# HGRN2 chunk scan: how the masked decay-level products are combined before the output matmul

A Trainium2 kernel in raw Bass, reviewed for correctness before it was run.

## The reference

~~~python
import math
import jax, jax.numpy as jnp
from jax import lax
import numpy as np
D_MODEL = 1024
BATCH = 1
SEQ = 512
DEPTH = 2
GRID_W = 64
CTX_LEN = 256
EPS = 1e-6
ROPE_THETA = 10000.0
Q_BLOCK = 128
MIX_HALF = D_MODEL // 2
HEAD_DIM = 64
GQA_Q_HEADS = MIX_HALF // HEAD_DIM
GQA_KV_HEADS = GQA_Q_HEADS // 4
GQA_IN = (GQA_Q_HEADS + 2 * GQA_KV_HEADS) * HEAD_DIM
HG_DK = 128
HG_DV = 128
HG_HEADS = MIX_HALF // HG_DV
HG_W = HG_HEADS * HG_DK
HG_IN = 5 * HG_W
GLA_CHUNK = 64
MLA_HEADS = MIX_HALF // HEAD_DIM
MLA_NOPE = 64
MLA_ROPE = 32
MLA_V = 64
MLA_Q_RANK = 384
MLA_KV_RANK = 256
MLA_IN = MLA_Q_RANK + MLA_KV_RANK + MLA_ROPE
S5_WIDTH = MIX_HALF
S5_GROUP = 16
S5_GROUPS = S5_WIDTH // S5_GROUP
S5_STATE = 64
EVEN_IN = GQA_IN + HG_IN
ODD_IN = MLA_IN + S5_WIDTH
MIX_OUT = 2 * MIX_HALF
PEER_HEADS = 8
PEER_KEYS = 128
N_EXPERTS = PEER_KEYS * PEER_KEYS
PEER_TOPK = 16
PEER_QDIM = 256
PEER_HALF = PEER_QDIM // 2
PEER_BLOCK = 128
N_EVEN = (DEPTH + 1) // 2
N_ODD = DEPTH // 2
kernel_name = 'hybrid_gqa_hgrn2_mla_s5_peer_dit'
def _rms_norm(x, g):
    xf = x.astype(jnp.float32)
    y = xf * lax.rsqrt(jnp.mean(xf * xf, axis=-1, keepdims=True) + EPS)
    return (y * g.astype(jnp.float32)).astype(x.dtype)
def _modulate(h, shift, scale):
    return h * (1.0 + scale) + shift
def _axial_angles(rows, rot_dim):
    axis_dim = rot_dim // 2
    inv = ROPE_THETA ** (-jnp.arange(0, axis_dim, 2, dtype=jnp.float32) / axis_dim)
    t = jnp.arange(rows * GRID_W)
    r = (t // GRID_W).astype(jnp.float32)
    col = (t % GRID_W).astype(jnp.float32)
    return r[:, None] * inv, col[:, None] * inv
def _rope_1d(x, ang):
    cos = jnp.cos(ang)[:, None, :]
    sin = jnp.sin(ang)[:, None, :]
    x1, x2 = jnp.split(x.astype(jnp.float32), 2, axis=-1)
    return jnp.concatenate([x1 * cos - x2 * sin, x1 * sin + x2 * cos], axis=-1).astype(x.dtype)
def _rope_2d(x, angs):
    xr, xc = jnp.split(x, 2, axis=-1)
    return jnp.concatenate([_rope_1d(xr, angs[0]), _rope_1d(xc, angs[1])], axis=-1)
def _attend(q, k, v):
    b, hk, g, t, dq = q.shape
    nb = t // Q_BLOCK
    qb = jnp.moveaxis(q.reshape(b, hk, g, nb, Q_BLOCK, dq), 3, 0)
    scale = dq ** -0.5
    def block(qi):
        s = jnp.einsum('bhgqd,bhkd->bhgqk', qi, k).astype(jnp.float32) * scale
        p = jax.nn.softmax(s, axis=-1).astype(v.dtype)
        return jnp.einsum('bhgqk,bhkd->bhgqd', p, v)
    o = lax.map(block, qb)
    return jnp.moveaxis(o, 0, 3).reshape(b, hk, g, t, v.shape[-1])
def _merge_heads(o):
    return o.transpose(0, 3, 1, 2, 4).reshape(o.shape[0], o.shape[3], -1)
def _gqa(pa, pc, qn_g, kn_g, angs, need_ctx):
    nq = GQA_Q_HEADS * HEAD_DIM
    nk = GQA_KV_HEADS * HEAD_DIM
    grp = GQA_Q_HEADS // GQA_KV_HEADS
    def parts(p):
        b_, t_ = p.shape[0], p.shape[1]
        q = _rms_norm(p[..., :nq].reshape(b_, t_, GQA_Q_HEADS, HEAD_DIM), qn_g)
        k = _rms_norm(p[..., nq:nq + nk].reshape(b_, t_, GQA_KV_HEADS, HEAD_DIM), kn_g)
        v = p[..., nq + nk:].reshape(b_, t_, GQA_KV_HEADS, HEAD_DIM)
        return q, k, v
    def qh(a):
        return a.reshape(a.shape[0], a.shape[1], GQA_KV_HEADS, grp, HEAD_DIM).transpose(0, 2, 3, 1, 4)
    def kh(a):
        return a.transpose(0, 2, 1, 3)
    q, k, v = parts(pa)
    qc, kc, vc = parts(pc)
    q = _rope_2d(q, angs)
    k = _rope_2d(k, angs)
    k_all = jnp.concatenate([kh(kc), kh(k)], axis=2)
    v_all = jnp.concatenate([kh(vc), kh(v)], axis=2)
    y = _merge_heads(_attend(qh(q), k_all, v_all))
    yc = _merge_heads(_attend(qh(qc), kh(kc), kh(vc))) if need_ctx else None
    return y, yc
def _gla_scan(q, k, v, logf, s0):
    q, k, v, logf = (a.astype(jnp.float32) for a in (q, k, v, logf))
    b, h, t, dk = q.shape
    n = t // GLA_CHUNK
    def chunks(a):
        return jnp.moveaxis(a.reshape(b, h, n, GLA_CHUNK, a.shape[-1]), 2, 0)
    lower = jnp.tril(jnp.ones((GLA_CHUNK, GLA_CHUNK), dtype=bool))[:, :, None]
    def step(state, blk):
        qc, kc, vc, lc = blk
        cum = jnp.cumsum(lc, axis=2)
        rel = cum[:, :, :, None, :] - cum[:, :, None, :, :]
        dec = jnp.exp(jnp.where(lower, rel, -jnp.inf))
        att = jnp.einsum('bhtc,bhtsc,bhsc->bhts', qc, dec, kc)
        out = (jnp.einsum('bhts,bhsv->bhtv', att, vc)
               + jnp.einsum('bhtc,bhcv->bhtv', qc * jnp.exp(cum), state))
        last = cum[:, :, -1:, :]
        state = (jnp.exp(last[:, :, 0, :, None]) * state
                 + jnp.einsum('bhsc,bhsv->bhcv', kc * jnp.exp(last - cum), vc))
        return state, out
    s_final, o = lax.scan(step, s0, (chunks(q), chunks(k), chunks(v), chunks(logf)))
    return jnp.moveaxis(o, 0, 2).reshape(b, h, t, v.shape[-1]), s_final
def _hgrn2(pa, pc, lb, onorm_g, need_ctx):
    def heads(a):
        return a.reshape(a.shape[0], a.shape[1], HG_HEADS, -1).transpose(0, 2, 1, 3)
    def parts(p):
        q = heads(p[..., :HG_W])
        fs = (heads(p[..., HG_W:2 * HG_W]), heads(p[..., 2 * HG_W:3 * HG_W]))
        i = heads(p[..., 3 * HG_W:4 * HG_W])
        g = p[..., 4 * HG_W:]
        return q, fs, i, g
    def gate(fraw, lbd):
        lbd = lbd[None, :, None, :]
        f = lbd + (1.0 - lbd) * jax.nn.sigmoid(fraw.astype(jnp.float32))
        return 1.0 - f, jnp.log(f)
    q, fs, i, g = parts(pa)
    qc, fcs, ic, gc = parts(pc)
    s_zero = jnp.zeros((pa.shape[0], HG_HEADS, HG_DK, HG_DV), jnp.float32)
    o = 0.0
    oc = 0.0
    for d in range(2):
        fl = (lambda a: jnp.flip(a, axis=2)) if d == 1 else (lambda a: a)
        kc_, lc_ = gate(fcs[d], lb[d])
        k_, l_ = gate(fs[d], lb[d])
        o_ctx, s_ctx = _gla_scan(fl(qc), fl(kc_), fl(ic), fl(lc_), s_zero)
        o_lat, _ = _gla_scan(fl(q), fl(k_), fl(i), fl(l_), s_ctx)
        o = o + fl(o_lat)
        if need_ctx:
            oc = oc + fl(o_ctx)
    def readout(o_, g_):
        o_ = _rms_norm(o_, onorm_g).transpose(0, 2, 1, 3)
        return o_.reshape(o_.shape[0], o_.shape[1], -1) * jax.nn.silu(g_)
    return readout(o, g), (readout(oc, gc) if need_ctx else None)
def _mla(pa, pc, qa_g, w_qup, kva_g, w_kvup, angs, need_ctx):
    r0 = MLA_Q_RANK
    r1 = MLA_Q_RANK + MLA_KV_RANK
    def parts(p, rotate):
        b_, t_ = p.shape[0], p.shape[1]
        q = (_rms_norm(p[..., :r0], qa_g) @ w_qup).reshape(b_, t_, MLA_HEADS, MLA_NOPE + MLA_ROPE)
        kv = (_rms_norm(p[..., r0:r1], kva_g) @ w_kvup).reshape(b_, t_, MLA_HEADS, MLA_NOPE + MLA_V)
        q_nope, q_rope = q[..., :MLA_NOPE], q[..., MLA_NOPE:]
        k_rope = p[..., r1:][:, :, None, :]
        if rotate:
            q_rope = _rope_2d(q_rope, angs)
            k_rope = _rope_2d(k_rope, angs)
        q = jnp.concatenate([q_nope, q_rope], axis=-1)
        k = jnp.concatenate([kv[..., :MLA_NOPE],
                             jnp.broadcast_to(k_rope, (b_, t_, MLA_HEADS, MLA_ROPE))], axis=-1)
        v = kv[..., MLA_NOPE:]
        return q.transpose(0, 2, 1, 3)[:, :, None], k.transpose(0, 2, 1, 3), v.transpose(0, 2, 1, 3)
    q, k, v = parts(pa, True)
    qc, kc, vc = parts(pc, False)
    k_all = jnp.concatenate([kc, k], axis=2)
    v_all = jnp.concatenate([vc, v], axis=2)
    y = _merge_heads(_attend(q, k_all, v_all))
    yc = _merge_heads(_attend(qc, kc, vc)) if need_ctx else None
    return y, yc
def _diag_scan(abar, bu, h0):
    bu = jnp.moveaxis(bu, 1, 0)
    if h0 is not None:
        bu = bu.at[0].add(abar * h0)
    a = jnp.broadcast_to(abar, (bu.shape[0], 1) + abar.shape)
    def combine(l, r):
        return l[0] * r[0], r[0] * l[1] + r[1]
    _, h = lax.associative_scan(combine, (a, bu))
    return jnp.moveaxis(h, 0, 1)
def _s5(ua, uc, a_re, a_im, log_dt, b_re, b_im, c_re, c_im, d_skip, w_glu, b_glu, need_ctx):
    f32 = jnp.float32
    def grp(u):
        return u.astype(f32).reshape(u.shape[0], u.shape[1], S5_GROUPS, S5_GROUP)
    u = grp(ua)
    ucg = grp(uc)
    dsk = d_skip.astype(f32).reshape(S5_GROUPS, S5_GROUP)
    y = dsk * u
    yc = dsk * ucg if need_ctx else None
    for d in range(2):
        fl = (lambda a: jnp.flip(a, axis=1)) if d == 1 else (lambda a: a)
        lam = lax.complex(a_re[d].astype(f32), a_im[d].astype(f32))
        dt = jnp.exp(log_dt[d].astype(f32))[:, None]
        abar = jnp.exp(lam * dt)
        bbar = ((abar - 1.0) / lam)[..., None] * lax.complex(b_re[d].astype(f32), b_im[d].astype(f32))
        cmat = lax.complex(c_re[d].astype(f32), c_im[d].astype(f32))
        h_ctx = _diag_scan(abar, jnp.einsum('btgc,gpc->btgp', fl(ucg), bbar), None)
        h_lat = _diag_scan(abar, jnp.einsum('btgc,gpc->btgp', fl(u), bbar), h_ctx[:, -1])
        y = y + fl(jnp.einsum('gcp,btgp->btgc', cmat, h_lat).real)
        if need_ctx:
            yc = yc + fl(jnp.einsum('gcp,btgp->btgc', cmat, h_ctx).real)
    def glu(y_):
        z = jax.nn.gelu(y_.reshape(y_.shape[0], y_.shape[1], S5_WIDTH), approximate=False)
        return z * jax.nn.sigmoid(z @ w_glu + b_glu)
    return glu(y), (glu(yc) if need_ctx else None)
def _peer(h, wq, keys, u_tab, v_tab):
    shp = h.shape
    blocks = h.reshape(-1, PEER_BLOCK, shp[-1])
    def block(hb):
        n = hb.shape[0]
        q = (hb @ wq).reshape(n, PEER_HEADS, 2, PEER_HALF)
        s = jnp.einsum('thpk,hpnk->thpn', q, keys).astype(jnp.float32)
        s1, i1 = lax.top_k(s[:, :, 0], PEER_TOPK)
        s2, i2 = lax.top_k(s[:, :, 1], PEER_TOPK)
        cand = (s1[..., :, None] + s2[..., None, :]).reshape(n, PEER_HEADS, PEER_TOPK * PEER_TOPK)
        cidx = (i1[..., :, None] * PEER_KEYS + i2[..., None, :]).reshape(n, PEER_HEADS, PEER_TOPK * PEER_TOPK)
        sc, pos = lax.top_k(cand, PEER_TOPK)
        eidx = jnp.take_along_axis(cidx, pos, axis=-1)
        gw = jax.nn.softmax(sc, axis=-1)
        a = jnp.einsum('thkd,td->thk', u_tab[eidx], hb)
        w = (jax.nn.gelu(a.astype(jnp.float32), approximate=False) * gw).astype(hb.dtype)
        return jnp.einsum('thk,thkd->td', w, v_tab[eidx])
    return lax.map(block, blocks).reshape(shp)
def setup_inputs(seed: int = 0) -> dict:
    key = jax.random.key(seed)
    ks = iter(jax.random.split(key, 48))
    f32 = jnp.float32
    def nrm(shape, scale):
        return jax.random.normal(next(ks), shape, f32) * scale
    def gain(shape):
        return 1.0 + 0.02 * jax.random.normal(next(ks), shape, f32)
    d = D_MODEL
    a_im = (jnp.pi * jnp.arange(S5_STATE, dtype=f32)
            + 0.01 * jax.random.normal(next(ks), (N_ODD, 2, S5_GROUPS, S5_STATE), f32))
    return {
        'x': nrm((BATCH, SEQ, d), 1.0),
        'c': nrm((BATCH, d), 1.0),
        'ctx': nrm((BATCH, CTX_LEN, d), 1.0),
        'c_ctx': nrm((d,), 1.0),
        'ada_w': nrm((DEPTH, d, 6 * d), d ** -0.5),
        'ada_b': nrm((DEPTH, 6 * d), 0.02),
        'norm1_g': gain((DEPTH, d)),
        'norm2_g': gain((DEPTH, d)),
        'ev_w_in': nrm((N_EVEN, d, EVEN_IN), d ** -0.5),
        'ev_w_out': nrm((N_EVEN, MIX_OUT, d), MIX_OUT ** -0.5),
        'gqa_qn_g': gain((N_EVEN, HEAD_DIM)),
        'gqa_kn_g': gain((N_EVEN, HEAD_DIM)),
        'hg_lb_logits': nrm((2, N_EVEN + 1, HG_W), 0.5),
        'hg_onorm_g': gain((N_EVEN, HG_DV)),
        'od_w_in': nrm((N_ODD, d, ODD_IN), d ** -0.5),
        'od_w_out': nrm((N_ODD, MIX_OUT, d), MIX_OUT ** -0.5),
        'mla_qa_g': gain((N_ODD, MLA_Q_RANK)),
        'mla_w_qup': nrm((N_ODD, MLA_Q_RANK, MLA_HEADS * (MLA_NOPE + MLA_ROPE)), MLA_Q_RANK ** -0.5),
        'mla_kva_g': gain((N_ODD, MLA_KV_RANK)),
        'mla_w_kvup': nrm((N_ODD, MLA_KV_RANK, MLA_HEADS * (MLA_NOPE + MLA_V)), MLA_KV_RANK ** -0.5),
        's5_a_re': -0.5 + nrm((N_ODD, 2, S5_GROUPS, S5_STATE), 0.01),
        's5_a_im': a_im,
        's5_log_dt': jax.random.uniform(next(ks), (N_ODD, 2, S5_GROUPS), f32,
                                        minval=math.log(1e-3), maxval=math.log(1e-1)),
        's5_b_re': nrm((N_ODD, 2, S5_GROUPS, S5_STATE, S5_GROUP), (2 * S5_GROUP) ** -0.5),
        's5_b_im': nrm((N_ODD, 2, S5_GROUPS, S5_STATE, S5_GROUP), (2 * S5_GROUP) ** -0.5),
        's5_c_re': nrm((N_ODD, 2, S5_GROUPS, S5_GROUP, S5_STATE), S5_STATE ** -0.5),
        's5_c_im': nrm((N_ODD, 2, S5_GROUPS, S5_GROUP, S5_STATE), S5_STATE ** -0.5),
        's5_d': nrm((N_ODD, S5_WIDTH), 1.0),
        's5_w_glu': nrm((N_ODD, S5_WIDTH, S5_WIDTH), S5_WIDTH ** -0.5),
        's5_b_glu': nrm((N_ODD, S5_WIDTH), 0.02),
        'peer_wq': nrm((DEPTH, d, PEER_HEADS * PEER_QDIM), d ** -0.5),
        'peer_keys': nrm((DEPTH, PEER_HEADS, 2, PEER_KEYS, PEER_HALF), PEER_HALF ** -0.5),
        'peer_u': nrm((DEPTH, N_EXPERTS, d), d ** -0.5),
        'peer_v': nrm((DEPTH, N_EXPERTS, d), PEER_HEADS ** -0.5),
        'final_g': gain((d,)),
    }
def reference(x, c, ctx, c_ctx, ada_w, ada_b, norm1_g, norm2_g, ev_w_in, ev_w_out, gqa_qn_g, gqa_kn_g,
              hg_lb_logits, hg_onorm_g, od_w_in, od_w_out, mla_qa_g, mla_w_qup, mla_kva_g, mla_w_kvup,
              s5_a_re, s5_a_im, s5_log_dt, s5_b_re, s5_b_im, s5_c_re, s5_c_im, s5_d, s5_w_glu, s5_b_glu,
              peer_wq, peer_keys, peer_u, peer_v, final_g):
    rows = x.shape[1] // GRID_W
    angs_gqa = _axial_angles(rows, HEAD_DIM)
    angs_mla = _axial_angles(rows, MLA_ROPE)
    lb_all = jnp.cumsum(jax.nn.softmax(hg_lb_logits.astype(jnp.float32), axis=1), axis=1)
    s_c = jax.nn.silu(c)
    s_ctx = jax.nn.silu(c_ctx)
    xc = ctx
    for layer in range(DEPTH):
        need_ctx = layer < DEPTH - 1
        j = layer // 2
        mod = jnp.split((s_c @ ada_w[layer] + ada_b[layer])[:, None, :], 6, axis=-1)
        modc = jnp.split(s_ctx @ ada_w[layer] + ada_b[layer], 6, axis=-1)
        h = _modulate(_rms_norm(x, norm1_g[layer]), mod[0], mod[1])
        hc = _modulate(_rms_norm(xc, norm1_g[layer]), modc[0], modc[1])
        if layer % 2 == 0:
            pa = h @ ev_w_in[j]
            pc = hc @ ev_w_in[j]
            ya, yac = _gqa(pa[..., :GQA_IN], pc[..., :GQA_IN], gqa_qn_g[j], gqa_kn_g[j], angs_gqa, need_ctx)
            yb, ybc = _hgrn2(pa[..., GQA_IN:], pc[..., GQA_IN:],
                             lb_all[:, j].reshape(2, HG_HEADS, HG_DK), hg_onorm_g[j], need_ctx)
            w_out = ev_w_out[j]
        else:
            pa = h @ od_w_in[j]
            pc = hc @ od_w_in[j]
            ya, yac = _mla(pa[..., :MLA_IN], pc[..., :MLA_IN], mla_qa_g[j], mla_w_qup[j],
                           mla_kva_g[j], mla_w_kvup[j], angs_mla, need_ctx)
            yb, ybc = _s5(pa[..., MLA_IN:], pc[..., MLA_IN:], s5_a_re[j], s5_a_im[j], s5_log_dt[j],
                          s5_b_re[j], s5_b_im[j], s5_c_re[j], s5_c_im[j], s5_d[j], s5_w_glu[j],
                          s5_b_glu[j], need_ctx)
            w_out = od_w_out[j]
        x = x + mod[2] * (jnp.concatenate([ya, yb], axis=-1) @ w_out)
        if need_ctx:
            xc = xc + modc[2] * (jnp.concatenate([yac, ybc], axis=-1) @ w_out)
        h = _modulate(_rms_norm(x, norm2_g[layer]), mod[3], mod[4])
        x = x + mod[5] * _peer(h, peer_wq[layer], peer_keys[layer], peer_u[layer], peer_v[layer])
        if need_ctx:
            hc = _modulate(_rms_norm(xc, norm2_g[layer]), modc[3], modc[4])
            xc = xc + modc[5] * _peer(hc, peer_wq[layer], peer_keys[layer], peer_u[layer], peer_v[layer])
    return _rms_norm(x, final_g)
_drawn_inputs = setup_inputs
def setup_inputs(seed=0):
    import zlib
    import numpy as np
    out = dict(_drawn_inputs(seed))
    spreads = {}
    factors = {'gqa_qn_g': 7.35,
     'gqa_kn_g': 8.0,
     'hg_onorm_g': 2.966,
     'mla_qa_g': 8.0,
     'mla_kva_g': 6.332,
     's5_a_re': 200.0,
     's5_b_glu': 64.0,
     'final_g': 24.065,
     's5_a_im': 64.0,
     's5_log_dt': 64.0,
     's5_b_re': 64.0,
     's5_b_im': 64.0,
     's5_c_re': 64.0,
     's5_c_im': 64.0}
    for name, (base, spread) in spreads.items():
        noise = np.random.default_rng([zlib.crc32(name.encode()), seed]).standard_normal(out[name].shape)
        drawn = base * np.exp(spread * noise) if base else spread * noise
        out[name] = __import__('jax').numpy.asarray(drawn.astype(out[name].dtype))
    for name, factor in factors.items():
        out[name] = (out[name] * factor).astype(out[name].dtype)
    return out
~~~

## The kernel before

This version passed the check below.

Parts that the change does not touch are left out, as marked.

~~~python
from contextlib import ExitStack
import numpy as np
import concourse.bass as bass
from concourse import mybir
F32 = mybir.dt.float32
F32R = mybir.dt.float32r
U32 = mybir.dt.uint32
ACT = mybir.ActivationFunctionType
ALU = mybir.AluOpType
AX = mybir.AxisListType
P = 128
D = 1024
DK = D // P
CTX, LAT = 256, 512
T = CTX + LAT
GRID_W = 64
EPS = 1e-6
BANK = 512
GQA_Q, GQA_KV, HEAD = 8, 2, 64
GQA_IN = (GQA_Q + 2 * GQA_KV) * HEAD
HG_HEADS = 4
EVEN_IN = GQA_IN + 5 * 512
MLA_H, MLA_NOPE, MLA_ROPE, MLA_V = 8, 64, 32, 64
MLA_QR, MLA_KVR = 384, 256
MLA_IN = MLA_QR + MLA_KVR + MLA_ROPE
ODD_IN = MLA_IN + 512
S5_G, S5_P, S5_C = 32, 64, 16
S5_WIDTH = S5_G * S5_C
PEER_H, KEYS, TOPK, QDIM = 8, 128, 16, 256
SLOTS = PEER_H * TOPK
EXPERTS = KEYS * KEYS
LOWEST = -3.0e38
FIRST_SEM, SEM_BANK = 100, 64
FETCH_SEM = FIRST_SEM + 2 * SEM_BANK
RING = 16
DENSE_TILES = (3, 2)
VEC = {}
# ... lines 38 to 40 left out
VEC_ROWS = sum(n for _, n in VEC.values())
# ... lines 42 to 49 left out
class Arena:
# ... lines 51 to 58 left out
    def sb(self, name, shape, dt=F32):
        return self.stack.enter_context(self.nc.sbuf_tensor(Arena.fresh(name), shape, dt))
    def sem(self, *names):
# ... lines 62 to 65 left out
        for name in names:
            assert len(self.sems) < SEM_BANK
            self.sems.append(self.nc.alloc_semaphore(Arena.fresh(name), num=base + len(self.sems)))
        got = self.sems[-len(names):]
        return got[0] if len(got) == 1 else got
    def clear(self):
        base = FIRST_SEM + (Arena.stages % 2) * SEM_BANK
        self.nc.gpsimd.sem_clear(range(base, base + len(self.sems)))
        for sem in self.sems:
            self.nc.release_semaphore(sem)
    def block(self):
        return self.stack.enter_context(self.nc.Block())
class ModPiece:
# ... lines 79 to 112 left out
    def to_channels(self, nc, pe, j):
        pe.wait_ge(self.row_ready, j + 1)
        for m in range(self.tiles):
            at = self.at + 2 * (self.tiles * j + m)
            last = nc.tensor.matmul(self.g.ps[:, at:at + 2], self.rows[:, j % 2, m * P:(m + 1) * P],
                                    self.g.pick, start=True, stop=True)
        last.then_inc(self.turned, 1)
    def keep(self, nc, dve):
# ... lines 121 to 140 left out
def stage_load_tokens(nc, g):
    with ExitStack() as stack:
# ... lines 143 to 189 left out
        def _(dve):
            nc.vector.memset(g.ones_d[:], 1.0 / D)
            mod.clear(nc, dve)
            dve.wait_ge(const_loaded, 16)
            nc.vector.tensor_reduce(g.pick, g.ident[:].rearrange("p (c s) -> p s c", s=32)[:, 0:2, :], AX.X, ALU.add)\
                .then_inc(pick_ready, 1)
            for j in range(T // P):
# ... lines 197 to 235 left out
STREAMS = ((1, 0, CTX), (0, CTX, T))
def stage_norm(nc, g, layer, which, t0, hi, lo, room, w_view, blocks, latents_first=False, later=None):
# ... lines 238 to 246 left out
    with ExitStack() as stack:
# ... lines 248 to 256 left out
        spent = sq[:, 2:4].rearrange("p k t -> p (k t)")
        mod = later and ModPiece(a, g, *later, 3 * BANK, 4 * BANK,
                                 rows=spent[:, 0:2 * BANK].rearrange("p (r c) -> p r c", r=2))
        block = a.block()
        ps = g.ps
        SPREAD, SUMS = 0, 2 * BANK
# ... lines 263 to 271 left out
        def _(act):
# ... lines 273 to 276 left out
            for k in range(DK):
                for i, (s, b, e) in enumerate(streams):
                    act.wait_ge(scaled, len(streams) * k + i + 1)
                    nc.scalar.activation(hi[:, k, cols(b, e)], x_n[:, k % 2, cols(b, e)], ACT.Identity,
                                         bias=g.mod[:, layer, shift + k, s:s + 1]).then_inc(hi_ready, 1)
                if mod and k in (4, 7):
                    mod.keep_row(nc, act, (4, 7).index(k))
        @block.tensor
        def _(pe):
            pe.wait_ge(added, DK - 1)
            for m in range(tiles):
                last = nc.tensor.matmul(ps[:, SUMS + m:SUMS + m + 1], sq[:, 0, m * P:(m + 1) * P],
                                        g.ones_d[:, 0:1], start=True, stop=True)
            last.then_inc(summed, 1)
            pe.wait_ge(turn_in, 1)
            for b, e in halves(n):
                last = nc.tensor.matmul(ps[:, SPREAD + b:SPREAD + e], g.ones_d[:],
                                        turned[:, b // P:e // P].rearrange("p m t -> p (m t)"), start=True, stop=True)
            last.then_inc(spread, 1)
            for j in range(mod.n if mod else 0):
# ... lines 297 to 344 left out
W_RING, W_COLS = 2, 256
# ... lines 346 to 349 left out
def stage_project_split(nc, g, name, h_hi, h_lo, w_view, blocks, room, kc=DK):
    RING, SLOTS_PS = W_RING, 4
    widest = max(cols for _, cols, _ in blocks)
    units = [(b, kind, place, out) for b, (_, _, us) in enumerate(blocks) for kind, place, out in us]
    with ExitStack() as stack:
# ... lines 355 to 371 left out
        def _(pe):
            for u, (b, kind, place, _) in enumerate(units):
# ... lines 374 to 378 left out
                for k in range(kc):
                    for i, (w, h) in enumerate(((w_hi, h_hi), (w_hi, h_lo), (w_lo, h_hi))):
                        start, stop = k == 0 and i == 0, k == kc - 1 and i == 2
                        if kind == "chunks":
                            left = h[:, k].rearrange("p (n o) -> p o n", o=S5_L)[:, place]
# ... lines 384 to 413 left out
        def _(dve):
# ... lines 415 to 420 left out
            for u in range(len(units)):
                if u % 2 == 0:
                    dve.wait_ge(summed, u + 1)
                    nc.vector.tensor_copy(units[u][3], result(u)).then_inc(kept_v, 1)
                if u in ends and ends[u] + RING < len(blocks):
                    lo(ends[u] + RING)
        @block.scalar
        def _(act):
# ... lines 429 to 435 left out
            for u in range(len(units)):
                if u % 2:
                    act.wait_ge(summed, u + 1)
                    nc.scalar.copy(units[u][3], result(u)).then_inc(kept_s, 1)
                if u in ends and ends[u] + RING < len(blocks):
                    hi(ends[u] + RING)
def channel_units(out, tiles):
# ... lines 443 to 448 left out
def stage_gqa_heads(nc, g, proj, q_t, k_t, spare, later):
    NT, NH, N = T // P, GQA_Q + GQA_KV, (GQA_Q + GQA_KV) * HEAD
    with ExitStack() as stack:
# ... lines 452 to 471 left out
        def _(dve):
# ... lines 473 to 475 left out
            own.settle()
            own(nc.vector.tensor_reduce(rstd[:], sq[:].rearrange("p t (h c) -> p t h c", c=HEAD), AX.X, ALU.add))
            own.settle()
            nc.vector.tensor_scalar(rstd[:], rstd[:], 1.0 / HEAD, EPS, ALU.mult, ALU.add).then_inc(root_in, 1)
# ... lines 480 to 500 left out
            for t in range(2, NT):
                for axis in range(2):
                    def half(x, i):
                        return x[:, t].rearrange("p (h a i c) -> p h a i c", a=2, i=2, c=16)[:, :, axis, i, :]
                    cos, sin = (rope[:, w, t - 2, axis, :].unsqueeze(1).to_broadcast([P, NH, 16]) for w in range(2))
                    parts = [scratch[:, 2 * axis + w, 0:NH * 16].rearrange("p (h c) -> p h c", c=16)
                             for w in range(2)]
                    parts += [scratch[:, 2 * axis + w, NH * 16:].rearrange("p (h c) -> p h c", c=16)
                              for w in range(2)]
                    own(nc.vector.tensor_tensor(parts[0], half(sq, 0), cos, ALU.mult))
# ... lines 511 to 552 left out
def stage_attention(nc, g, units):
    widest = max(u[1].shape[1] for u in units)
    with ExitStack() as stack:
# ... lines 556 to 568 left out
        TURN = 4 * BANK
# ... lines 570 to 575 left out
        def _(pe):
            def scores(p):
# ... lines 578 to 580 left out
                for i, (lo, hi) in enumerate(parts):
                    for u in (2 * p, 2 * p + 1):
                        q, k = units[u][0], units[u][1]
                        last = nc.tensor.matmul(scores_at(u, lo, hi), q, k[:, lo:hi], start=True, stop=True)
                        if i == len(parts) - 1:
                            last.then_inc(scores_ready, 1)
# ... lines 587 to 616 left out
        def _(dve):
            own = Steps(dve, own_v)
            def maximum(u):
                n = units[u][1].shape[1]
                dve.wait_ge(scores_ready, u + 1)
                if u >= 2:
                    dve.wait_ge(exps_ready, u - 1)
                nc.vector.tensor_reduce(neg_max[:, u % 2], scores_at(u, 0, n), AX.X, ALU.max,
                                        negate=True).then_inc(max_ready, 1)
            def normalise(u):
                n = units[u][1].shape[1]
# ... lines 628 to 671 left out
def build(nc, d, out, until=99, keep=None):
# ... lines 673 to 679 left out
    with ExitStack() as stack:
        a = Arena(nc, stack)
        psum = stack.enter_context(nc.psum_tensor("banks", [P, 8 * BANK], F32))
        g.ps = psum
        g.fetched = [nc.alloc_semaphore(f"fetched{r}", num=FETCH_SEM + r) for r in range(RING)]
# ... lines 685 to 699 left out
HG_LEVELS = (64, 32, 16, 8, 4, 2, 1)
NL = len(HG_LEVELS) + 1
def stage_hgrn2_gates(nc, g, hg, forget, keep_k, cum, spare, later):
    N = HG_HEADS * T
# ... lines 704 to 761 left out
            for d in range(2):
                dve.wait_ge(sig_ready, d + 1)
                for h in range(HG_HEADS):
                    own(nc.vector.tensor_scalar(keep_k[:, d * 4 + h], keep_k[:, d * 4 + h], lb[:, 3, d, h:h + 1],
                                                lb[:, 4, d, h:h + 1], ALU.mult, ALU.add))
                own.settle()
                nc.vector.tensor_scalar(keep_k[:, d * 4:d * 4 + 4], keep_k[:, d * 4:d * 4 + 4], 1e-19, None,
                                        ALU.max).then_inc(f_ready, 1)
            for d in range(2):
                dve.wait_ge(log_ready, d + 1)
                own(nc.vector.tensor_scalar(keep_k[:, d * 4:d * 4 + 4], keep_k[:, d * 4:d * 4 + 4], -1.0, 1.0,
                                            ALU.mult, ALU.add))
                for h in range(HG_HEADS):
                    src, out = forget[:, h], cum[:, d * 4 + h]
                    if d:
                        src, out = src[:, ::-1], out[:, ::-1]
                    last = nc.vector.tensor_tensor_scan(out, restart[:, d][:, ::-1] if d else restart[:, d], src,
                                                        0.0, ALU.mult, ALU.add)
                    if h < HG_HEADS - 1:
                        own(last)
                last.then_inc(cum_done, 1)
            mod.keep(nc, dve)
def stage_hgrn2_scan(nc, g, hg, hg_v, keep_k, cum, y_t):
    NC = T // P
    units = [(d, h) for d in range(2) for h in range(HG_HEADS)]
    orders = [list(range(NC)), [1, 0] + list(range(NC - 1, 1, -1))]
    with ExitStack() as stack:
        a = Arena(nc, stack)
        masks = a.sb("masks", [P, NL * P])
        z_even = a.sb("z", [P, len(HG_LEVELS), T])
        expo = a.sb("expo", [P, 2, T])
        q_dec_even = a.sb("q_dec", [P, T])
        k_dec = a.sb("k_dec", [P, T])
        k_tok = a.sb("k_tok", [P, T])
        last_decs = a.sb("last_dec", [P, 2, NC])
        spent = hg[:, 1:3].rearrange("p d h t -> p (d h) t")
        z_of = (z_even[:], spent[:, 0:len(HG_LEVELS)])
        q_dec_of = (q_dec_even[:], spent[:, len(HG_LEVELS)])
        state = a.sb("state", [P, 2, P])
        pairs = a.sb("pairs", [P, 2, NL * P])
        (mask_loaded, expo_in, expo_out, z_ready, multiplied, k_turned, k_tok_ready, gram_ready, pairs_ready,
         out_ready, out_kept, update_ready, state_ready, own_v) = a.sem(
            "mask_loaded", "expo_in", "expo_out", "z_ready", "multiplied", "k_turned", "k_tok_ready", "gram_ready",
            "pairs_ready", "out_ready", "out_kept", "update_ready", "state_ready", "own_v")
        block = a.block()
        ps = g.ps
        E = len(HG_LEVELS) + 2
        GRAM, TURN, OUT, UPD = 0, 4 * BANK, 6 * BANK, 7 * BANK
        def sides(m, x, d):
            v = x.rearrange("p (b i t) -> p b i t", i=2, t=m)
            r = v[:, :, 0, m - 1:m] if d == 0 else v[:, :, 1, 0:1]
            return v[:, :, 1 - d, :], v[:, :, d, :], r.to_broadcast([P, T // (2 * m), m])
        shares = [range(E * i // NC, E * (i + 1) // NC) for i in range(NC)]
        @block.sync
        def _(sp):
            for d in range(2):
                if d:
                    sp.wait_ge(pairs_ready, HG_HEADS * NC)
                sp.dma_start(masks[:], g.d["k_hg_masks"][d]).then_inc(mask_loaded, 16)
        @block.scalar
        def _(act):
            def exponentials(u, steps):
                for e in steps:
                    act.wait_ge(expo_in, u * E + e + 1)
                    d, h = units[u]
                    source = cum[:, d * 4 + h] if e == len(HG_LEVELS) else expo[:, e % 2]
                    nc.scalar.activation(expo[:, e % 2], source, ACT.Exp).then_inc(expo_out, 1)
            exponentials(0, range(E))
            for u, (d, h) in enumerate(units):
                act.wait_ge(k_turned, u + 1)
                nc.scalar.copy(k_tok[:], ps[:, TURN:TURN + T]).then_inc(k_tok_ready, 1)
                for i, c in enumerate(orders[d]):
                    if u + 1 < len(units):
                        exponentials(u + 1, shares[i])
                    if d == 0:
                        act.wait_ge(out_ready, u * NC + i + 1)
                        nc.scalar.copy(y_t[:, 4 + h, c * P:(c + 1) * P], ps[:, OUT:OUT + P]).then_inc(out_kept, 1)
        @block.gpsimd
        def _(pool):
            for u, (d, h) in enumerate(units):
                q, k = hg[:, 0, h], keep_k[:, d * 4 + h]
                if u >= 2:
                    pool.wait_ge(out_ready, (u - 1) * NC)
                for e in range(E):
                    x = expo[:, e % 2]
# ... lines 847 to 858 left out
        def _(dve):
            own = Steps(dve, own_v)
            def prepare(u, steps):
# ... lines 862 to 866 left out
                def differences(e):
# ... lines 868 to 871 left out
                    if e < len(HG_LEVELS):
                        m = HG_LEVELS[e]
                        cq, ck, r = sides(m, c, d)
                        xq, xk, _ = sides(m, x, d)
                        own(nc.vector.tensor_tensor(xq, cq, r, ALU.subtract))
                        nc.vector.tensor_tensor(xk, r, ck, ALU.subtract).then_inc(expo_in, 1)
                    elif e == len(HG_LEVELS):
                        dve.sem_inc(expo_in, 1)
                    else:
                        nc.vector.tensor_tensor(x.rearrange("p (n t) -> p n t", t=P), last_of.to_broadcast([P, NC, P]),
                                                c.rearrange("p (n t) -> p n t", t=P), ALU.subtract).then_inc(expo_in, 1)
                if u >= 2 and 0 in steps:
                    dve.wait_ge(out_ready, (u - 1) * NC)
                if 0 in steps:
                    differences(0)
                for e in steps:
                    if e + 1 < E:
                        differences(e + 1)
                    dve.wait_ge(expo_out, u * E + e + 1)
                    x = expo[:, e % 2]
                    if e < len(HG_LEVELS):
                        m = HG_LEVELS[e]
                        own(nc.vector.tensor_tensor(sides(m, z[:, e], d)[0], sides(m, x, d)[0], sides(m, q, d)[0],
                                                    ALU.mult))
                        if e == len(HG_LEVELS) - 1:
                            own.settle()
                            dve.sem_inc(z_ready, 1)
                    elif e == len(HG_LEVELS):
                        own(nc.vector.tensor_copy(last_dec.unsqueeze(2),
                                                  x.rearrange("p (n t) -> p n t", t=P)[:, :, 0:1] if d else
                                                  x.rearrange("p (n t) -> p n t", t=P)[:, :, P - 1:P]))
            prepare(0, range(E))
            for u, (d, h) in enumerate(units):
                last_dec = last_decs[:, u % 2]
                def mask_pairs(i, u=u):
                    n = u * NC + i
                    dve.wait_ge(gram_ready, n + 1)
                    if n >= 2:
                        dve.wait_ge(out_ready, n - 1)
                    nc.vector.tensor_tensor(pairs[:, n % 2], ps[:, GRAM + (n % 2) * 1024:GRAM + (n % 2) * 1024 + 1024],
                                            masks[:], ALU.mult).then_inc(pairs_ready, 1)
                dve.wait_ge(mask_loaded, 16 * (d + 1))
                mask_pairs(0)
                for i, ch in enumerate(orders[d]):
                    n = u * NC + i
                    if i + 1 < NC:
                        mask_pairs(i + 1)
                    dve.wait_ge(update_ready, n + 1)
                    if i >= 1:
                        dve.wait_ge(state_ready, n)
                    if i == 0:
                        nc.vector.tensor_copy(state[:, i % 2], ps[:, UPD:UPD + P]).then_inc(state_ready, 1)
                    else:
                        nc.vector.scalar_tensor_tensor(out=state[:, i % 2], in0=state[:, 1 - i % 2],
                                                       scalar=last_dec[:, ch:ch + 1], in1=ps[:, UPD:UPD + P],
                                                       op0=ALU.mult, op1=ALU.add).then_inc(state_ready, 1)
                    if d == 1:
                        dve.wait_ge(out_ready, n + 1)
                        out = y_t[:, 4 + h, ch * P:(ch + 1) * P]
                        nc.vector.tensor_tensor(out, out, ps[:, OUT:OUT + P], ALU.add).then_inc(out_kept, 1)
                    if u + 1 < len(units):
                        prepare(u + 1, shares[i])
        @block.tensor
        def _(pe):
            for u, (d, h) in enumerate(units):
                unit = d * 4 + h
                z, q_dec = z_of[u % 2], q_dec_of[u % 2]
                pe.wait_ge(multiplied, (u + 1) * E)
                if u:
                    pe.wait_ge(k_tok_ready, u)
                for c in range(NC):
                    last = nc.tensor.transpose(ps[:, TURN + c * P:TURN + (c + 1) * P], k_dec[:, c * P:(c + 1) * P],
                                               g.ident[:])
                last.then_inc(k_turned, 1)
                def gram(i, u=u, d=d, h=h, unit=unit, z=z):
                    n = u * NC + i
                    t = slice(orders[d][i] * P, (orders[d][i] + 1) * P)
                    at = GRAM + (n % 2) * 1024
                    if n >= 2:
                        pe.wait_ge(pairs_ready, n - 1)
                    for e in range(len(HG_LEVELS)):
                        nc.tensor.matmul(ps[:, at + e * P:at + (e + 1) * P], z[:, e, t], z[:, e, t],
                                         start=True, stop=True)
                    e = NL - 1
                    nc.tensor.matmul(ps[:, at + e * P:at + (e + 1) * P], keep_k[:, unit, t], hg[:, 0, h, t],
                                     start=True, stop=True).then_inc(gram_ready, 1)
                pe.wait_ge(z_ready, u + 1)
                gram(0)
                pe.wait_ge(k_tok_ready, u + 1)
                for i, c in enumerate(orders[d]):
                    n = u * NC + i
                    if i + 1 < NC:
                        gram(i + 1)
                    v = hg_v[:, c, h * P:(h + 1) * P]
                    if n:
                        pe.wait_ge(state_ready, n)
                    nc.tensor.matmul(ps[:, UPD:UPD + P], k_tok[:, c * P:(c + 1) * P], v, start=True, stop=True)\
                        .then_inc(update_ready, 1)
                    pe.wait_ge(pairs_ready, n + 1)
                    if n:
                        pe.wait_ge(out_kept, n)
                    if i:
                        nc.tensor.matmul(ps[:, OUT:OUT + P], state[:, 1 - i % 2], q_dec[:, c * P:(c + 1) * P],
                                         start=True, stop=False)
                    for e in range(NL):
                        last = nc.tensor.matmul(ps[:, OUT:OUT + P], v, pairs[:, n % 2, e * P:(e + 1) * P],
                                                start=(i == 0 and e == 0), stop=(e == NL - 1))
                    last.then_inc(out_ready, 1)
def stage_hgrn2_readout(nc, g, hg, y_t, w, w_rows):
    with ExitStack() as stack:
        a = Arena(nc, stack)
        sq = a.sb("sq", [P, HG_HEADS, T])
        silu = hg[:, 3]
        NT = T // P
        rstd = a.sb("rstd", [P, HG_HEADS, NT])
        turned = sq[:].rearrange("p h (m t) -> p h m t", t=P)
        squared, summed, root_in, rooted, turn_in, spread, silu_ready, normed, w_loaded, own_v = a.sem(
            "squared", "summed", "root_in", "rooted", "turn_in", "spread", "silu_ready", "normed", "w_loaded",
            "own_v")
        block = a.block()
        ps = g.ps
        SUMS = 7 * BANK + 256
        gain = g.vec[:, VEC["onorm"][0]:VEC["onorm"][0] + 1]
        @block.sync
        def _(sp):
            load_rows(sp, w, w_rows, w_loaded)
            sp.wait_ge(w_loaded, 16 * len(w_rows))
        @block.scalar
        def _(act):
            for h in range(HG_HEADS):
                nc.scalar.activation(sq[:, h], y_t[:, 4 + h], ACT.Square).then_inc(squared, 1)
            act.wait_ge(root_in, 1)
            nc.scalar.activation(rstd[:], rstd[:], ACT.Sqrt).then_inc(rooted, 1)
            nc.scalar.activation(silu, hg[:, 3], ACT.Silu).then_inc(silu_ready, 1)
        @block.tensor
        def _(pe):
            for h in range(HG_HEADS):
                pe.wait_ge(squared, h + 1)
                for m in range(NT):
                    at = SUMS + h * NT + m
                    last = nc.tensor.matmul(ps[:, at:at + 1], sq[:, h, m * P:(m + 1) * P], g.ones_d[:, 0:1],
                                            start=True, stop=True)
            last.then_inc(summed, 1)
            for h in range(HG_HEADS):
                pe.wait_ge(turn_in, h + 1)
                for lo, hi in halves(T):
                    last = nc.tensor.matmul(ps[:, h * 1024 + lo:h * 1024 + hi], g.ones_d[:],
                                            turned[:, h, lo // P:hi // P].rearrange("p m t -> p (m t)"),
                                            start=True, stop=True)
                last.then_inc(spread, 1)
        @block.vector
# ... lines 1023 to 1049 left out
def stage_mix_out(nc, g, layer, y_t, t0, w):
    n = T - t0
    with ExitStack() as stack:
# ... lines 1053 to 1064 left out
        def _(pe):
            for m in range(DK):
# ... lines 1067 to 1070 left out
                for k in range(DK):
                    if m == 0:
                        pe.wait_ge(y_lo_ready, k + 1)
                    for i, (u, y) in enumerate(((w_hi, y_hi), (w_hi, y_lo), (w_lo, y_hi))):
                        for lo, hi in halves(n):
                            last = nc.tensor.matmul(ps[:, at + lo:at + hi], u[:, m % 2, k], y[:, k, lo:hi],
                                                    start=(k == 0 and i == 0), stop=(k == DK - 1 and i == 2))
                last.then_inc(summed, 1)
        @block.scalar
# ... lines 1080 to 1114 left out
def stage_scores(nc, g, layer, q_t, scores_d, x_d, n):
    NT, G2 = n // P, 2 * PEER_H
    with ExitStack() as stack:
# ... lines 1118 to 1138 left out
        def _(pe):
# ... lines 1140 to 1144 left out
            for t in range(NT):
# ... lines 1146 to 1148 left out
                for i in range(G2):
                    last = nc.tensor.matmul(ps[:, at + i * P:at + (i + 1) * P], q_t[:, i, t * P:(t + 1) * P],
                                            keys_t[:, i], start=True, stop=True)
                last.then_inc(scored, 1)
        @block.scalar
# ... lines 1154 to 1163 left out
TB, QUAD, HOTS, GROUP = 32, 4, 4, 4
U_RING, U_ROWS, V_RING, V_ROWS, GATE_ROWS = 8, 3, 16, 8, 16
ROUTE_STEPS = 31
WIDE, NARROW = 4, 4
PAIRS = WIDE * TOPK + (TOPK - WIDE) * NARROW
# ... lines 1169 to 1202 left out
def stage_peer_activate(nc, g, layer, hi, lo, scores_d, acts_d, table, plan, expert, weight):
# ... lines 1204 to 1206 left out
    HALF = DK // 2
    with ExitStack() as stack:
# ... lines 1209 to 1251 left out
        TURN, ACTS, GATE, H = 0, 2 * BANK, 4 * BANK, 6 * BANK
# ... lines 1253 to 1260 left out
        def _(sp):
# ... lines 1262 to 1269 left out
            def store_parts(events):
                for kind, q in events:
                    if kind == "quad" and q % (TB // QUAD) == TB // QUAD - 1:
                        at = q // (TB // QUAD)
                        sp.wait_ge(kept, plan.at[kind, q] + 1)
# ... lines 1275 to 1280 left out
            for i in range(KEYS):
                if U_ROWS <= i + U_ROWS - 1 < KEYS and i:
                    load(i + U_ROWS - 1)
                if i:
# ... lines 1285 to 1299 left out
        def _(pool):
            def fetch(s):
# ... lines 1302 to 1306 left out
                pool.indirect_dma_start(
                    out=ring[:, s % U_RING, :], out_offset=None, in_=rows_of_u,
                    in_offset=bass.IndirectOffsetOnAxis(ap=expert[:, t, s % SLOTS:s % SLOTS + 1], axis=0))\
                    .then_inc(fetched[s % U_RING], 16)
            for s in range(plan.rows):
                fetch(s)
        @block.tensor
        def _(pe):
# ... lines 1315 to 1323 left out
            def products(i, half):
                pe.wait_ge(ut_ready, 2 * i + half + 1)
                if half == 0 and i >= 2:
                    pe.wait_ge(gelued, i - 1)
                out = ps[:, ACTS + i % 2 * BANK:ACTS + i % 2 * BANK + ND]
# ... lines 1329 to 1333 left out
            def turn_h(j):
# ... lines 1335 to 1337 left out
                for k in range(DK):
                    out = ps[:, H + k * P:H + (k + 1) * P]
                    nc.tensor.matmul(out, hi[:, k, t * P:(t + 1) * P], ident_r[:], start=True, stop=False)
                    last = nc.tensor.matmul(out, lo[:, k, t * P:(t + 1) * P], ident_r[:], start=False, stop=True)
                last.then_inc(h_turned, 1)
            def gates(events):
                for event in events:
# ... lines 1345 to 1356 left out
                    else:
                        pe.wait_ge(hot_ready, q + 1)
                        pe.wait_ge(first_ready, q + 1)
                        for j in range(QUAD):
                            last = nc.tensor.matmul(out[:, j * P:(j + 1) * P], first_hot[:, q % HOTS, j],
                                                    gate_hot[:, q % HOTS, j], start=True, stop=True)
                    last.then_inc(multiplied, 1)
            pe.wait_ge(ident_ready, 1)
# ... lines 1365 to 1378 left out
        def _(act):
# ... lines 1380 to 1391 left out
            def keep(events):
                for event in events:
# ... lines 1394 to 1402 left out
                    else:
                        at, t = divmod(q * QUAD, TB)
                        if t == 0 and at >= 2:
                            act.wait_ge(part_stored[at % 2], 16 * (at // 2))
                        nc.scalar.copy(part[:, at % 2, :, t:t + QUAD], bank.rearrange("p (t m) -> p m t", m=P))\
# ... lines 1408 to 1453 left out
        def _(dve):
# ... lines 1455 to 1468 left out
            def lookup(i, step):
# ... lines 1470 to 1479 left out
                else:
                    own(nc.vector.tensor_reduce(found[:, i], hot, AX.X, ALU.add))
            def route(rank, step):
                t = plan.order[rank]
# ... lines 1484 to 1495 left out
                elif step == 16:
# ... lines 1497 to 1500 left out
                    for lo_a, hi_a, n_b, c in ((0, WIDE, TOPK, 0), (WIDE, TOPK, NARROW, WIDE * TOPK)):
                        shape = [P, PEER_H, hi_a - lo_a, n_b]
                        pairs = cand[:, :, c:c + (hi_a - lo_a) * n_b].rearrange("p h (a b) -> p h a b", b=n_b)
                        own(nc.vector.tensor_tensor(pairs, sides[:, :, 0, lo_a:hi_a].unsqueeze(3).to_broadcast(shape),
                                                    sides[:, :, 1, 0:n_b].unsqueeze(2).to_broadcast(shape), ALU.add))
                elif step < 19:
# ... lines 1507 to 1535 left out
                elif step < 28:
                    before = [d for d in plan.order[:rank] if d < plan.dense]
                    if step == 27 and before:
                        dve.wait_ge(multiplied, plan.at["slots", before[-1]] + 1)
                    lookup(0, step - 25)
# ... lines 1541 to 1552 left out
            def normalise(rank):
                t = plan.order[rank]
                dve.wait_ge(soft_out, rank + 1)
                own(nc.vector.tensor_reduce(gate_sum[:], gate[:, gate_of(t)], AX.X, ALU.add))
                own.settle()
                own(nc.vector.reciprocal(gate_sum[:], gate_sum[:]))
# ... lines 1559 to 1581 left out
            for s in range(plan.end):
# ... lines 1583 to 1593 left out
                rank, step = s // 32 + 1, s % 32
                if rank < NT and step < ROUTE_STEPS:
                    route(rank, step)
                for past in range(1, NT):
                    if s == plan.normal_row(past):
                        normalise(past)
                while q < plan.quads and plan.quad_row(q) <= s:
                    one_hots(q)
                    q += 1
# ... lines 1603 to 1607 left out
def stage_peer_mix(nc, g, layer, acts_d, table, x_d, plan, expert, weight, spans):
    ND, NG = plan.dense * P, plan.fetched
    GROUPS, BANKS, PER = KEYS // GROUP, 4, plan.rows // (KEYS // GROUP)
    RESIDENT = ND * DK <= BANKS * BANK
    rows_of_v = g.d["peer_v"].rearrange("l e d -> (l e) d")
    v_rows = g.d["peer_v"][layer].rearrange("(a b) d -> a b d", b=KEYS)
    with ExitStack() as stack:
# ... lines 1615 to 1629 left out
        ACC = 4 * BANK
# ... lines 1631 to 1641 left out
        def _(sp):
            for j in range(KEYS):
                i, r = divmod(j, GROUP)
                if r == 0 and j >= V_ROWS:
                    sp.wait_ge(y_done, groups_done(i - V_ROWS // GROUP + 1))
                if j % GATE_ROWS == 0:
# ... lines 1648 to 1656 left out
        def _(pool):
            for s in range(plan.rows):
# ... lines 1659 to 1661 left out
                pool.indirect_dma_start(
                    out=ring[:, s % V_RING, :], out_offset=None, in_=rows_of_v,
                    in_offset=bass.IndirectOffsetOnAxis(ap=expert[:, t, s % SLOTS:s % SLOTS + 1], axis=0))\
                    .then_inc(fetched[s % V_RING], 16)
        @block.scalar
# ... lines 1667 to 1671 left out
        def _(pe):
# ... lines 1673 to 1678 left out
            for i in range(GROUPS):
                if RESIDENT:
                    for j in range(i * GROUP, (i + 1) * GROUP):
                        ready(j)
                        for m in range(DK):
                            last = product(j, m, j == 0 and m * ND % BANK == 0,
                                           j == KEYS - 1 and (m + 1) * ND % BANK == 0)
                    last.then_inc(y_done, 1)
                else:
# ... lines 1688 to 1705 left out
        def _(dve):
# ... lines 1707 to 1721 left out
            def weighted_row(s):
                t, k = divmod(s, SLOTS)
                if t and k == 0:
                    dve.wait_ge(half_kept, t)
                    nc.vector.tensor_tensor(y_tok[:, t - 1], y_tok[:, t - 1], acc(1), ALU.add).then_inc(summed, 1)
# ... lines 1727 to 1739 left out
            for i in range(GROUPS):
                for m in range(DK):
                    u = i * DK + m
                    for s in range(u * PER // DK, (u + 1) * PER // DK):
                        weighted_row(s)
                    if i + 1 < GROUPS and m % 2 == 0:
                        multiply((i + 1) * GROUP + m // 2)
                    if u and not RESIDENT:
                        add(u - 1)
            if RESIDENT:
# ... lines 1750 to 1767 left out
def stage_rms_channels(nc, g, x, kc, gain, factor=1.0):
    n = x.shape[2]
    with ExitStack() as stack:
# ... lines 1771 to 1779 left out
        SPREAD, SUMS = 0, 2 * BANK
# ... lines 1781 to 1821 left out
def stage_mla_heads(nc, g, q_a, kv_a, k_rope, q_t, k_t, v_tok):
    QH, KH = MLA_NOPE + MLA_ROPE, MLA_NOPE + MLA_V
    NQ, NK = MLA_QR // P, MLA_KVR // P
    with ExitStack() as stack:
# ... lines 1826 to 1838 left out
        SWAP = 6 * BANK
# ... lines 1840 to 1860 left out
        def _(pe):
# ... lines 1862 to 1877 left out
            for h in range(MLA_H + 1):
# ... lines 1879 to 1881 left out
                nc.tensor.matmul(ps[0:MLA_ROPE, SWAP + (h % 2) * BANK:SWAP + (h % 2 + 1) * BANK], swap[:], x,
                                 start=True, stop=True).then_inc(swapped, 1)
        @block.scalar
        def _(act):
# ... lines 1886 to 1923 left out
TWO_PI = 6.283185
ROUND = 1.5 * 2.0 ** 23
# ... lines 1926 to 1929 left out
def stage_s5(nc, g, u_n, z_t, later):
    N, L = 2 * S5_TILES, S5_L
    with ExitStack() as stack:
# ... lines 1933 to 1959 left out
        kernels_d = nc.dram_tensor("s5_kernels", (S5_C, 8, 4, 15 * S5_C), F32).ap()
# ... lines 1961 to 1984 left out
        TR = 4 * BANK
        U_ROUNDS, W_ROUNDS, BATCHES = 8, 16, 8
# ... lines 1987 to 2467 left out
def peer(nc, g, layer, t0, until=99):
    n = T - t0
    spans = [(0, LAT, CTX, 0)] + ([(LAT, T, 0, 1)] if t0 == 0 else [])
    with ExitStack() as stack:
# ... lines 2472 to 2474 left out
        scores_d = nc.dram_tensor(f"scores{layer}", (n // P, P, 2 * PEER_H, KEYS), F32).ap()
        acts_d = nc.dram_tensor(f"activations{layer}", (KEYS, P, nd), F32).ap()
        table = nc.dram_tensor(f"gate_table{layer}", (P, nd // TB, KEYS, TB), F32).ap()
        x_d = nc.dram_tensor(f"x_kept{layer}", (P, DK, T), F32).ap()
# ... lines 2479 to 2628 left out
def constants():
# ... lines 2630 to 2644 left out
    return {"k_rope_mla": np.ascontiguousarray(np.stack([cos, sin], 1)), "k_rope_swap": swap,
            "k_s5_steps": np.tile(steps, (P, 1)),
            "k_hg_masks": masks.reshape(2, P, NL * P), "k_ident": np.eye(P, dtype=np.float32),
            "k_iota": np.tile(np.arange(P, dtype=np.float32), (P, 1)), "k_rope_gqa": np.ascontiguousarray(gqa)}
def kernel(**inputs):
# ... lines 2650 to 2654 left out
    d = {name: nc.dram_tensor(name, v.shape, mybir.dt.from_np(v.dtype), kind="ExternalInput").ap()
         for name, v in arrays.items()}
    out = nc.dram_tensor("out", (1, LAT, D), F32, kind="ExternalOutput").ap()
# ... lines 2658 to 2661 left out
~~~

## The change

For each chunk the scan forms eight Gram blocks (seven decay levels and the diagonal), masks them and applies them to the values. The rewrite masks all eight blocks into one scratch tile and sums them over the level axis on the vector engine. The tensor engine then needs one value matmul per chunk instead of eight accumulating ones. The double-buffered `pairs` tile shrinks from `[P, 2, NL * P]` to `[P, 2, P]`, so SBUF use in this stage falls as well.

~~~diff
--- before.py
+++ after.py
@@ -797,9 +797,10 @@
         spent = hg[:, 1:3].rearrange("p d h t -> p (d h) t")
         z_of = (z_even[:], spent[:, 0:len(HG_LEVELS)])
         q_dec_of = (q_dec_even[:], spent[:, len(HG_LEVELS)])
         state = a.sb("state", [P, 2, P])
-        pairs = a.sb("pairs", [P, 2, NL * P])
+        masked = a.sb("masked", [P, NL * P])
+        pairs = a.sb("pairs", [P, 2, P])
         (mask_loaded, expo_in, expo_out, z_ready, multiplied, k_turned, k_tok_ready, gram_ready, pairs_ready,
          out_ready, out_kept, update_ready, state_ready, own_v) = a.sem(
             "mask_loaded", "expo_in", "expo_out", "z_ready", "multiplied", "k_turned", "k_tok_ready", "gram_ready",
             "pairs_ready", "out_ready", "out_kept", "update_ready", "state_ready", "own_v")
@@ -907,10 +908,13 @@
                     n = u * NC + i
                     dve.wait_ge(gram_ready, n + 1)
                     if n >= 2:
                         dve.wait_ge(out_ready, n - 1)
-                    nc.vector.tensor_tensor(pairs[:, n % 2], ps[:, GRAM + (n % 2) * 1024:GRAM + (n % 2) * 1024 + 1024],
-                                            masks[:], ALU.mult).then_inc(pairs_ready, 1)
+                    own(nc.vector.tensor_tensor(masked[:], ps[:, GRAM + (n % 2) * 1024:GRAM + (n % 2) * 1024 + 1024],
+                                                masks[:], ALU.mult))
+                    own.settle()
+                    nc.vector.tensor_reduce(out=pairs[:, n % 2], in_=masked[:].rearrange("p (e t) -> p t e", t=P),
+                                            op=ALU.add, axis=AX.X).then_inc(pairs_ready, 1)
                 dve.wait_ge(mask_loaded, 16 * (d + 1))
                 mask_pairs(0)
                 for i, ch in enumerate(orders[d]):
                     n = u * NC + i
@@ -972,12 +976,10 @@
                         pe.wait_ge(out_kept, n)
                     if i:
                         nc.tensor.matmul(ps[:, OUT:OUT + P], state[:, 1 - i % 2], q_dec[:, c * P:(c + 1) * P],
                                          start=True, stop=False)
-                    for e in range(NL):
-                        last = nc.tensor.matmul(ps[:, OUT:OUT + P], v, pairs[:, n % 2, e * P:(e + 1) * P],
-                                                start=(i == 0 and e == 0), stop=(e == NL - 1))
-                    last.then_inc(out_ready, 1)
+                    nc.tensor.matmul(ps[:, OUT:OUT + P], v, pairs[:, n % 2], start=(i == 0), stop=True)\
+                        .then_inc(out_ready, 1)
 def stage_hgrn2_readout(nc, g, hg, y_t, w, w_rows):
     with ExitStack() as stack:
         a = Arena(nc, stack)
         sq = a.sb("sq", [P, HG_HEADS, T])
~~~

## The check

The check is the build for the chip, then a run in the instruction-level simulator with its race detector on. The run must end, and the outputs must be finite and agree with the reference within bounds. The ways it can end:

A. it passes
B. a data race: two accesses to the same memory (SBUF, PSUM or DRAM) that nothing orders, a PSUM bank conflict among them
C. a semaphore race: a wait that different increments can meet, or an increment or clear that is not ordered with a wait and can change what the wait sees
D. deadlock or hang: instructions wait on each other for ever, whether the build finds the cycle, the simulator stops, or the run times out
E. NaN or inf turns up in an output or on the way
F. wrong values: finite, but they differ from the reference by more than the check allows
G. a read of memory that was never written or still holds another tile's data, or an access out of bounds
H. the build refuses the kernel: no space, an operand or instruction that the hardware rules do not allow, or a check of the builder such as low-precision accumulation
I. the chip stops the program with an error

## The review, before the run

**Reuse of `masked` (least trusted).** `masked` is one tile with no second slot. Only the vector engine touches it: `tensor_tensor` writes it and `tensor_reduce` reads it.
- Read after write: the multiply goes through `own(...)`, and `own.settle()` stands before the reduce. The Vector engine page says a same-engine read-after-write needs such a wait, so this one is required and present.
- Write after write: multiply n is settled before multiply n+1 is issued.
- Write after read: reduce n increments `pairs_ready`, not `own_v`, and multiply n+1 does not wait for it. `mask_pairs(0)` is followed directly by `mask_pairs(1)`. That call waits for `gram_ready` 2, and gram n=1 on the tensor engine waits for no `pairs_ready`. For n'>=2, gram n' waits for `pairs_ready >= n'-1`, which covers reduce n'-2 but not reduce n'-1. No semaphore therefore orders reduce n before multiply n+1. Only the in-order vector queue does.

An in-order stream reads its elements before a later instruction overwrites them, so values are safe. A detector that demanded a semaphore for same-engine write-after-read would object. The stage may already do the same with `expo`: the level multiply reads `expo[:, e % 2]`, and the `differences` call two levels later overwrites it. The lines that could hold a settle there are not shown, so this doubt stays partly open.

**`pairs` slots.** Reduce n writes `pairs[:, n % 2]` after `dve.wait_ge(out_ready, n - 1)`, so output n-2, the slot's last reader, is finished. The tensor engine reads slot n after `pe.wait_ge(pairs_ready, n + 1)`. Safe.

**Gram banks.** Gram n refills its 1024 columns after `pairs_ready >= n-1`, which means reduce n-2 is done. That reduce was issued after multiply n-2 had settled, so the PSUM read is over. Safe.

**`masks` reload.** The sync engine waits for `pairs_ready` 24 (4 heads x 6 chunks). Reduce 23 follows its settled multiply, so the old masks are no longer in use. Safe.

**Counts.** `pairs_ready` still rises once per chunk, to 48. `out_ready` still rises once per chunk, now on the only value matmul. `own_v` gains 48 increments, and in this stage only `Steps` on the vector engine uses it. No count changes for another engine.

**Deadlock.** `settle` waits only for vector instructions already issued. The order of `mask_pairs`, state update, output add and `prepare` is unchanged, so no new cycle appears.

**PSUM accumulation.** With i=0 the matmul has `start=(i == 0), stop=True`: one clean write. With i>0 the state matmul starts the group over the same 128 columns and the value matmul adds with `start=False`. `out_kept >= n` still guards the bank. Safe.

**Shapes and layout.** `masked` is level-major, since gram e lands at `at + e * P`. `"p (e t) -> p t e"` gives `[P, 128, 8]` with steps 1 and 128, and the X reduction leaves `[P, 128]`. Partition s and column t keep their places, so `v` as stationary operand still contracts over s. All 1024 columns of `masked` are written before the read.

**Numerics.** Summing `v.T @ pairs_e` over e equals `v.T @ sum(pairs_e)`. The tiles stay fp32, and so does the reduction, so no low-precision rule applies. If the level masks are disjoint, the sum adds zeros to one term. Masked-out products were multiplied by zero before too, so no new NaN source appears. A rounding change could in principle flip a near-tied PEER choice, but that is unlikely.

**Space and build.** Old `pairs` took 8 KiB per partition. The new tiles take 4 KiB + 1 KiB. The vector engine may read PSUM, and the multiply still has only one PSUM input. The reduce is SBUF to SBUF with an ordinary strided input.

Chances: A 80%, B 11%, C 1%, D 1%, E 1%, F 3%, G 1%, H 2%, I 0%.

Forecast: A.

## The result

The version failed with a data race.

~~~text
RaceCondition: Single-core race (core 0)
WRITE(masked) without proper synchronization with prior op READ(masked) which is DVE instruction #410, but this WRITE is only synchronized with DVE instructions through #409.
Prior Instruction I-4745 : DVE TensorReduce wait:S[own_v_5]>=16 out=[dt.float32@pairs_set:[[256, 128], [1, 128]]] in=[dt.float32@masked_set:[[1024, 128], [1, 128], [128, 8]]] op=AluOpType.add axis=AxisListType.X  update:S[pairs_ready]++1
Current Instruction I-4747 : DVE TensorTensor wait:S[gram_ready]>=2 out=[dt.float32@masked_set:[[1024, 128], [1, 1024]]] in=[dt.float32@banks_set+1024:[[4096, 128], [1, 1024]], dt.float32@masks_set:[[1024, 128], [1, 1024]]] op=AluOpType.mult  update:S[own_v_5]++1
~~~

## The repair

A later version passed the same check. Against the failing version:

~~~diff
--- before.py
+++ after.py
@@ -903,18 +903,20 @@
                                                   x.rearrange("p (n t) -> p n t", t=P)[:, :, P - 1:P]))
             prepare(0, range(E))
             for u, (d, h) in enumerate(units):
                 last_dec = last_decs[:, u % 2]
                 def mask_pairs(i, u=u):
                     n = u * NC + i
                     dve.wait_ge(gram_ready, n + 1)
                     if n >= 2:
                         dve.wait_ge(out_ready, n - 1)
+                    if n:
+                        dve.wait_ge(pairs_ready, n)
                     own(nc.vector.tensor_tensor(masked[:], ps[:, GRAM + (n % 2) * 1024:GRAM + (n % 2) * 1024 + 1024],
                                                 masks[:], ALU.mult))
                     own.settle()
                     nc.vector.tensor_reduce(out=pairs[:, n % 2], in_=masked[:].rearrange("p (e t) -> p t e", t=P),
                                             op=ALU.add, axis=AX.X).then_inc(pairs_ready, 1)
                 dve.wait_ge(mask_loaded, 16 * (d + 1))
                 mask_pairs(0)
                 for i, ch in enumerate(orders[d]):
                     n = u * NC + i
~~~

## Why

**The fault.** The change puts one scratch tile, `masked = a.sb("masked", [P, NL * P])`, between two vector instructions in `mask_pairs`. The `tensor_tensor` writes it and the `tensor_reduce` reads it. Each call writes the same bytes again, so multiply n+1 must be ordered after reduce n. For n = 0 no line did that.

`own.settle()` cannot supply that order where it stands. It runs between the multiply and the reduce, so it covers the write before the read within one call. The reduce is not wrapped in `own(...)`; its completion is signalled only by `.then_inc(pairs_ready, 1)`. Before the repair, no printed line made the vector engine wait on `pairs_ready`.

**Which trips the message names.** The prior instruction writes `pairs_set` with no offset, which is slot 0. The current one waits for `gram_ready` >= 2, so n + 1 = 2 and n = 1. Its input at `banks_set+1024` agrees, since GRAM is 0 and n % 2 is 1. The pair is therefore reduce 0 and multiply 1 of the first unit.

**Why only through #409.** Reduce 0 waits for `own_v` >= 16. In the printed lines, `prepare(0, range(E))` gives seven subtractions, seven level multiplies and one `last_dec` copy under `own`, which is 15. Multiply 0 is the sixteenth. Reduce 0 is #410 and follows multiply 0 directly, so that wait proves completion through #409.

Nothing after it proves more. `mask_pairs(0)` is followed in trip i = 0 by `mask_pairs(i + 1)`. For n = 1 the guard `if n >= 2:` skips the `out_ready` wait. `gram_ready` >= 2 brings nothing either: gram 1 skips `pe.wait_ge(pairs_ready, n - 1)` by its own `if n >= 2:`. For later chunks with i >= 1 the `out_ready` and `gram_ready` waits reach only reduce n-2. At the first chunk of a later unit, gram n follows the output matmul that waited for `pairs_ready` >= n, so there `gram_ready` does reach reduce n-1.

The old code had no such reuse. Its multiply wrote `pairs[:, n % 2]`, read by the tensor engine, and the `out_ready` wait guarded the slot.

**The repair.** These lines remove the race:

`if n:`
`dve.wait_ge(pairs_ready, n)`

`pairs_ready` rises once per chunk, in the printed lines only from the reduce. A value of n therefore means that reduces 0 to n-1 have completed, and multiply n starts after the last read of `masked`. For n = 0 there is no earlier reader. In code order, reduce n-1 comes before this wait on the same queue, so the wait adds no cycle. It holds across units, because n counts over all of them.

This is a real completion edge and not a way of quieting the check. The other lines of the repair diff are unchanged context. A second `masked` slot would move the reuse one chunk later, to reduce n-2, which the existing `out_ready` wait already reaches; that form was not run.

**Not settled.** The message names only the first pair. Later trips may have been ordered in part through `prepare` and its `expo_out` waits, some lines of which are left out. Whether values ever came out wrong is not shown.

## On a chip

Harm on a chip is not shown: the Trainium skill's Vector engine page measures stale data for a same-engine read after a write with no semaphore, but gives no measurement for a write after a read. The vector queue is strictly in order and the reduce reads as it streams, so the values may well survive. That is inference from the skill pages and the code.

## The review in hindsight

The review found the exact cause and forecast A. It wrote "No semaphore therefore orders reduce n before multiply n+1. Only the in-order vector queue does." It went on with "An in-order stream reads its elements before a later instruction overwrites them, so values are safe." That answers whether values are right, but the check runs a race detector that asks for an order. The review named that risk too ("A detector that demanded a semaphore for same-engine write-after-read would object.") and left it partly open, but gave a race only 11%.

The supporting comparison, "The stage may already do the same with `expo`", rested on lines that are left out, and the review said so. The forecast still put A at 80%.

Printed code pointed the other way. The level multiply that reads `expo` is wrapped in `own(...)`, so a later settle can cover it, while the new reduce is not. The state update is closer still. The vector engine reads one `state` slot and overwrites it a trip later, and the passing version had it wait on its own semaphore: `dve.wait_ge(state_ready, n)`. That wait orders the same kind of reuse, though it also orders the read of the slot just written, and multiply 1 had nothing like it for `masked`.

## What to carry to other kernels

When a change adds a single scratch tile inside a repeated helper, check the edge from the last read of one call to the first write of the next, even if both run on one engine. The race detector here did not take queue order as that edge; it wanted synchronisation that reaches the reader, and the repair supplied a wait on the semaphore the reader increments. Check which semaphore the reader signals: a settle on another counter that stands before the reader, as here, does not cover it.
